# A change to a kernel

A Trainium2 kernel in raw Bass. Each change is traced through the code before it is run; then its result is given, and at the end why.

## The inputs

From the reference program:

~~~python
D_MODEL = 2048
BATCH = 1
SEQ = 512
DEPTH = 1
HEAD_DIM = 64
ATTN_HEADS = 16
ATTN_KV_HEADS = 4
ATTN_GROUP = ATTN_HEADS // ATTN_KV_HEADS
ATTN_WIDTH = ATTN_HEADS * HEAD_DIM
KV_WIDTH = ATTN_KV_HEADS * HEAD_DIM
WINDOW = 128
BLOCK = 128
RWKV_HEADS = 16
RWKV_HEAD_SIZE = 64
RWKV_WIDTH = RWKV_HEADS * RWKV_HEAD_SIZE
DECAY_RANK = 64
ICLR_RANK = 64
VRES_RANK = 32
GATE_RANK = 160
SHIFT_WIDTH = 3 * RWKV_WIDTH + DECAY_RANK + ICLR_RANK + GATE_RANK
FFN_HIDDEN = -(-8 * D_MODEL // (3 * 256)) * 256
IN_SPLITS = (ATTN_WIDTH, KV_WIDTH, KV_WIDTH, SHIFT_WIDTH, D_MODEL, D_MODEL)
N_IN = sum(IN_SPLITS)
NORM_EPS = 1e-5
LNX_EPS = 64e-5
kernel_name = 'hybrid_swa_sink_alibi_rwkv7_gated_swiglu'
_drawn_inputs = setup_inputs
def setup_inputs(seed: int = 0) -> dict:
    key = jax.random.key(seed)
    ks = jax.random.split(key, 32)
    L, D, C = DEPTH, D_MODEL, RWKV_WIDTH
    def nrm(k, shape, scale):
        return jax.random.normal(k, shape, jnp.float32) * scale
    def uni(k, shape, lo, hi):
        return jax.random.uniform(k, shape, jnp.float32, lo, hi)
    return {
        'x': nrm(ks[0], (BATCH, SEQ, D), 1.0),
        'norm_mix': 1.0 + nrm(ks[1], (L, D), 0.02),
        'norm_ffn': 1.0 + nrm(ks[2], (L, D), 0.02),
        'norm_final': 1.0 + nrm(ks[3], (D,), 0.02),
        'w_in': nrm(ks[4], (L, D, N_IN), D ** -0.5),
        'attn_sinks': nrm(ks[5], (L, ATTN_HEADS), 0.5),
        'tshift_mix': uni(ks[6], (L, SHIFT_WIDTH), 0.0, 1.0),
        'decay_up': nrm(ks[7], (L, DECAY_RANK, C), 0.1 * DECAY_RANK ** -0.5),
        'decay_bias': uni(ks[8], (L, C), -5.0, 1.0),
        'iclr_up': nrm(ks[9], (L, ICLR_RANK, C), 0.1 * ICLR_RANK ** -0.5),
        'iclr_bias': nrm(ks[10], (L, C), 0.1),
        'gate_up': nrm(ks[11], (L, GATE_RANK, C), GATE_RANK ** -0.5),
        'k_k': 0.85 + nrm(ks[12], (L, C), 0.05),
        'k_a': 1.0 + nrm(ks[13], (L, C), 0.05),
        'r_k': nrm(ks[14], (L, RWKV_HEADS, RWKV_HEAD_SIZE), 0.1),
        'lnx_w': 1.0 + nrm(ks[15], (L, C), 0.02),
        'lnx_b': nrm(ks[16], (L, C), 0.02),
        'vres_down': nrm(ks[17], (L - 1, D, VRES_RANK), D ** -0.5),
        'vres_mix': uni(ks[18], (L - 1, VRES_RANK), 0.0, 1.0),
        'vres_up': nrm(ks[19], (L - 1, VRES_RANK, C), VRES_RANK ** -0.5),
        'vres_bias': 1.0 + nrm(ks[20], (L - 1, C), 0.1),
        'w_branch_attn': nrm(ks[21], (L, ATTN_WIDTH, D), ATTN_WIDTH ** -0.5),
        'w_branch_rwkv': nrm(ks[22], (L, C, D), C ** -0.5),
        'w_out': nrm(ks[23], (L, D, D), D ** -0.5),
        'ffn_gate': nrm(ks[24], (L, D, FFN_HIDDEN), D ** -0.5),
        'ffn_up': nrm(ks[25], (L, D, FFN_HIDDEN), D ** -0.5),
        'ffn_down': nrm(ks[26], (L, FFN_HIDDEN, D), FFN_HIDDEN ** -0.5),
    }
def setup_inputs(seed=0):
    import zlib
    import numpy as np
    out = dict(_drawn_inputs(seed))
    spreads = {}
    factors = {'norm_mix': 4.288,
     'norm_ffn': 13.488,
     'norm_final': 25.405,
     'attn_sinks': 154.244,
     'decay_up': 22.786,
     'iclr_up': 4.41,
     'iclr_bias': 4.307,
     'k_k': 45.403,
     'k_a': 3.442,
     'lnx_w': 64.0,
     'lnx_b': 64.0}
    for name, (base, spread) in spreads.items():
        noise = np.random.default_rng([zlib.crc32(name.encode()), seed]).standard_normal(out[name].shape)
        drawn = base * np.exp(spread * noise) if base else spread * noise
        out[name] = __import__('jax').numpy.asarray(drawn.astype(out[name].dtype))
    for name, factor in factors.items():
        out[name] = (out[name] * factor).astype(out[name].dtype)
    return out
~~~

## The kernel

This version passes the check below. Parts that the changes do not touch are left out, as marked.

~~~python
import math
from contextlib import ExitStack
import numpy as np
import concourse.bass as bass
from concourse import mybir
P = 128
D_MODEL, T_SEQ = 2048, 512
KD = D_MODEL // P
HEADS, HD = 16, 64
KV_HEADS = 4
GROUP = HEADS // KV_HEADS
WIDTH = HEADS * HD
# ... lines 13 to 46 left out
CHUNK_F = 512
CHUNKS = FFN_HIDDEN // CHUNK_F
# ... lines 49 to 60 left out
S_PAIR = 16 * 2 * 4
# ... lines 62 to 94 left out
PARTS = ("u2", "u3", "c22", "c12", "hid1", "c21", "hid2", "t2", "t1", "sa", "sb")
DOWN_PARTS = ("u2", "u3", "c22", "c12", "c21")
LAST_PARTS = ("p7", "p5", "u2")
def part(j, name, a=1):
    if j < CHUNKS:
        return (j * len(PARTS) + PARTS.index(name)) * 2 + a + 1
    names = LAST_PARTS if j == LAST else DOWN_PARTS
    first = CHUNKS * len(PARTS) + (j - CHUNKS) * len(DOWN_PARTS)
    return (first + names.index(name)) * 2 + a + 1
# ... lines 104 to 126 left out
    before = len(EARLY) * HK + len(LATE) + sum(len(PRODUCTS) * n // 2 for n in GROUP_PAIRS[:g])
# ... lines 128 to 148 left out
def build_layer(nc, xT, w_slots, w_ups, w_gu, w_down, norms, pair_cst, low_mu,
# ... lines 150 to 153 left out
    MUL, ADD, SUB = ALU.mult, ALU.add, ALU.subtract
    V, A, PE = nc.vector, nc.scalar, nc.tensor
# ... lines 156 to 230 left out
    S, SA = rw("S", [P]), rw("SA", [P])
# ... lines 232 to 263 left out
    u2buf, u3buf, c22buf = (place(at, n, [2, CHUNK_F])
                            for at, n in ((176, "u2buf"), (180, "u3buf"), (184, "c22buf")))
# ... lines 266 to 280 left out
    with ExitStack() as ctx:
        def sem(name):
            return ctx.enter_context(nc.semaphore(name))
# ... lines 284 to 297 left out
        sq_used = sem("sq_used")
        ms_ready, rms_ready = sem("ms_ready"), sem("rms_ready")
        h_hi_ready, h_lo_ready = sem("h_hi_ready"), sem("h_lo_ready")
        low_ready, shifted = sem("low_ready"), sem("shifted")
        vt_done, vtok_ready = sem("vt_done"), sem("vtok_ready")
        scores_done, stats_ready, exp_done = sem("scores_done"), sem("stats_ready"), sem("exp_done")
        probs_ready, pt_done, pt_read = sem("probs_ready"), sem("pt_done"), sem("pt_read")
        pv_done, pv_read = sem("pv_done"), sem("pv_read")
        yatt_stored = sem("yatt_stored")
        ups_loaded = [sem(f"ups_loaded{s}") for s in range(2)]
        cp_ready, ups_done, up_read = sem("cp_ready"), sem("ups_done"), sem("up_read")
        cum_ready, exps_ready = sem("cum_ready"), sem("exps_ready")
        ksq_ready, kn_done, kn_read, kn_root = (
            sem("ksq_ready"), sem("kn_done"), sem("kn_read"), sem("kn_root"))
        prep_ready, bonus_done, bonus_read = sem("prep_ready"), sem("bonus_done"), sem("bonus_read")
        tok_done, tok_read, g_done, g_read = (
            sem("tok_done"), sem("tok_read"), sem("g_done"), sem("g_read"))
        xb_read = sem("xb_read")
        l_read = sem("l_read")
        ln_done, ln_read, lv_done, lv_read = (
            sem("ln_done"), sem("ln_read"), sem("lv_done"), sem("lv_read"))
        x_done, x_read, w1_done, w1_read = (
            sem("x_done"), sem("x_read"), sem("w1_done"), sem("w1_read"))
        p2_done, p2_seen, p2_read = sem("p2_done"), sem("p2_seen"), sem("p2_read")
        join_w_done, join_x_done, join_done = sem("join_w_done"), sem("join_x_done"), sem("join_done")
        join_w_read, join_x_read, join_read = sem("join_w_read"), sem("join_x_read"), sem("join_read")
        g_seen, join_seen = sem("g_seen"), sem("join_seen")
        spread_ready, spread_done, base_ready = (
            sem("spread_ready"), sem("spread_done"), sem("base_ready"))
        m1_done, rhs_ready, m2_done, u_ready = (
            sem("m1_done"), sem("rhs_ready"), sem("m2_done"), sem("u_ready"))
        m3_done, s_ready, sa_ready = sem("m3_done"), sem("s_ready"), sem("sa_ready")
        y_done, y_read = sem("y_done"), sem("y_read")
        var_done, var_read, var_root = sem("var_done"), sem("var_read"), sem("var_root")
        y_fin, y_stored = sem("y_fin"), sem("y_stored")
        gate_ready, gate_stored = sem("gate_ready"), [sem(f"gate_stored{s}") for s in range(2)]
        yb_hi, attn_lo, rwkv_lo, rows_free = sem("yb_hi"), sem("attn_lo"), sem("rwkv_lo"), sem("rows_free")
        gin_loaded = [sem(f"gin_loaded{s}") for s in range(2)]
        attn_half, merge_read = sem("attn_half"), sem("merge_read")
        mrg_ready, m_hi_ready, m_lo_ready = sem("mrg_ready"), sem("m_hi_ready"), sem("m_lo_ready")
        xin_loaded = [sem(f"xin_loaded{s}") for s in range(2)]
        bank_read = sem("bank_read")
        x2_ready, x2sq_ready, acc_ready = sem("x2_ready"), sem("x2sq_ready"), sem("acc_ready")
        h_raw_ready, s_sums_ready = sem("h_raw_ready"), sem("s_sums_ready")
        s_hi_ready, s_lo_ready = sem("s_hi_ready"), sem("s_lo_ready")
        x2_turned, xt_stored, x2_moved = sem("x2_turned"), sem("xt_stored"), sem("x2_moved")
        block_loaded = {11: rows_loaded[0:2], 12: rows_loaded[2:4], 22: rows_loaded[4:6],
                        21: rows_loaded[6:8]}
        rows_before = {11: 48, 12: 48, 22: 32, 21: 32}
        sums_ready, t2_added = sem("sums_ready"), [sem(f"t2_added{h}") for h in range(2)]
# ... lines 348 to 355 stand in the diff
        added = {b: sem(f"added{b}") for b in block_at}
        fin1_loaded, gin_before = sem("fin1_loaded"), 8 * KD
        fin0_loaded = {22: gin_loaded[0], 12: gin_loaded[1], 11: xin_loaded[0], 21: xin_loaded[1]}
        fin_ready, fin_squared, fin_turned, resid_copied = (
            sem("fin_ready"), sem("fin_squared"), sem("fin_turned"), sem("resid_copied"))
        tail_mean, tail_root = sem("tail_mean"), sem("tail_root")
        tail_inverse, tail_spread, scale_copied = sem("tail_inverse"), sem("tail_spread"), sem("scale_copied")
        pool_out, out_ready, out_stored = sem("pool_out"), sem("out_ready"), sem("out_stored")
        heads = [slice(e * HD, e * HD + HD) for e in range(2)]
        time_half = [slice(h * HALF_T, (h + 1) * HALF_T) for h in range(2)]
        bank_a, bank_b, bank_c, bank_d = (R[0], R[1]), (R[4], R[5]), (dense[0], dense[1]), (R[2], R[3])
        def blocks(j):
            return wblock if depth(j) == HK else tight
        def block_pieces(j, b, h, into):
            up, bottom = (b % 10) - 1, b // 10 - 1
            if j < CHUNKS:
                tiles = w_gu[2 * CT * j + up:2 * CT * (j + 1) + up - 1:2]
                rows = slice((bottom * HK + h * HK // 2) * P, (bottom * HK + (h + 1) * HK // 2) * P)
                return [(wblock[into][:, :, h * HK // 2 * P:(h + 1) * HK // 2 * P],
                         tiles[:, :, rows].rearrange("m p n -> p m n"))]
            pieces = []
            for k, count, tile in down_parts(j, b, h):
                first = tile // FG * KD + CT * (2 * ((j - CHUNKS) % 2) + up)
                rows = slice(tile % FG * P, (tile % FG + count) * P)
                pieces.append((blocks(j)[into][:, :, k * P:(k + count) * P],
                               w_down[first:first + CT][:, :, rows].rearrange("m p n -> p m n")))
            return pieces
        def block_wait(engine, j, b, k):
            h = 2 * k // HK
            engine.wait_ge(block_loaded[b][h], rows_before[b] + 16 * block_dmas(j, b, h))
        def sum_rows(n, b):
            half, cols = b // 10 - 1, (2 * n + b % 10 - 1) * CHUNK_F
            return sum_dram[2 * half:2 * half + 2][:, :, cols:cols + CHUNK_F].rearrange("m p c -> p m c")
        def out_rows(m0, m1, h):
            return out[m0:m1, :, time_half[h]].rearrange("k p t -> p k t")
        def out_tiles(m0, m1, h):
            return resid[m0 // CT][:, m0 % CT:m0 % CT + m1 - m0, time_half[h]]
        def resid_of(m):
            return resid[m // CT][:, m % CT, :]
        def rows_of(j, buf, a):
            if j >= CHUNKS:
                return buf[:, a, :]
            return buf[:].rearrange("p x (c s n) -> p (x c) s n", s=2, n=P)[:, :, a, :]
        def like_rows(j, ap):
            return ap[:] if j >= CHUNKS else ap[:].rearrange("p (c n) -> p c n", n=P)
        def bank_of(j, product):
            if product in (6, 4):
                return bank_b
            if product in (5, 3):
                return bank_d
# ... lines 406 to 440 left out
        def _(sp):
# ... lines 442 to 495 left out
                    load(index(i, 2, MERGE0 + u))
                    sp.wait_ge(merge_read, m - 1)
                    sp.dma_start(gin[u][:], gates_dram[bass.ds(m * 2, 2)].rearrange("k p t -> p k t")
                                 ).then_inc(gin_loaded[u], 16)
            for s in range(2):
                load(index(0, 2, OUT0 + s))
            sp.wait_ge(m_lo_ready, KD)
            for m in range(2):
                sp.dma_start(xin[m][:], xT[m]).then_inc(xin_loaded[m], 16)
            with sp.Fori(1, KD // 2) as i:
                for u in range(2):
                    m = i * 2 + u
                    load(index(i, 2, OUT0 + u))
                    sp.wait_ge(x2_ready, m - 1)
                    sp.dma_start(xin[u][:], xT[m]).then_inc(xin_loaded[u], 16)
            def load_block(j, b):
                for h in range(2):
                    for into, src in block_pieces(j, b, h, b):
                        sp.dma_start(into, src).then_inc(block_loaded[b][h], 16)
            def store_s(j, product, piece, stored):
                cols = s_dram[S_ROWS[product]][:, 4 * j * CHUNK_F:4 * (j + 1) * CHUNK_F]
                placed = cols.rearrange("i (x q n) -> q i x n", q=4, n=32)
                for q in range(4):
                    sp.dma_start(placed[q], piece[32 * q:32 * (q + 1), :].rearrange("i (x n) -> i x n", n=32)
                                 ).then_inc(stored, 16)
            def load_s(j, product):
                if j not in range(CHUNKS - 1, LAST - 1, 2):
                    return
                g = (j - CHUNKS + 1) // 2
                count = GROUP_PAIRS[g]
                sp.wait_ge(item_done, after(j, product))
                cols = s_dram[S_ROWS[product]][:, 32 * g * HALF_T:4 * (8 * g + count) * HALF_T]
                found = cols.rearrange("i (x b n) -> b i x n", b=4, n=P)
                for b in range(4):
                    into = S_raw[product][32 * b:32 * (b + 1), 0:count, :]
                    sp.dma_start(into.rearrange("i k (s n) -> i (k s) n", n=P), found[b]
                                 ).then_inc(s_loaded[product], 16)
            sp.wait_ge(tile_done, DOWN0 - 1)
            load_block(0, 11)
            sp.wait_ge(tile_done, DOWN0)
            load_block(0, 12)
            load_block(0, 22)
            load_block(0, 21)
            def move_x2(m):
                rows = sum_dram[:].rearrange("t p c -> (t p) c").rearrange(
                    "(b i) (m q n) -> m q i b n", i=32, q=4, n=32)
                turned = x2_dram[m].rearrange("(q i) (b n) -> q i b n", i=32, n=32)
                for q in range(4):
                    sp.dma_start(rows[m, q], turned[q]).then_inc(x2_moved, 16)
            for j in range(LAST):
# ... lines 546 to 553 stand in the diff
                    for b in (22, 12, 11, 21):
                        sp.wait_ge(added[b], 16 * (PASSES - 2))
# ... lines 556 to 571 stand in the diff
                    move_x2(2 * j - 1)
                sp.wait_ge(ring_lo_ready, after(j, 5))
                load_block(j + 1, 11)
                load_s(j, 5)
                load_s(j, 6)
                load_s(j, 2)
                sp.wait_ge(sums_ready, sum_of(j, 4, depth(j) - 1))
                load_block(j + 1, 12)
                sp.wait_ge(ring_lo_ready, after(j, 3))
                load_block(j + 1, 22)
                load_s(j, 3)
                sp.wait_ge(ring_lo_ready, after(j, 4))
                load_block(j + 1, 21)
                load_s(j, 4)
            for b in (22, 12, 11, 21):
                sp.wait_ge(added[b], 16 * (PASSES - 1))
                for a in range(2):
                    sp.dma_start(fin0[b][a][:], sum_rows(0, b)[:, a, :]).then_inc(fin0_loaded[b], 16)
            for h in range(2):
                for m0, m1 in OUT_PARTS[h]:
                    if m1 <= POOL_TILES[h]:
                        sp.wait_ge(pool_out, m1)
                    else:
                        sp.wait_ge(out_ready, h * (KD - POOL_TILES[0]) + m1 - POOL_TILES[h])
                    sp.dma_start(out_rows(m0, m1, h), out_tiles(m0, m1, h)).then_inc(out_stored, 16)
            sp.wait_ge(out_stored, 16 * (len(OUT_PARTS[0]) + len(OUT_PARTS[1]) + len(POOL_PARTS)))
        @block.gpsimd
        def _(pool):
            def low_part(ix):
                n, s, _ = ix
                pool.wait_ge(hi_ready, n + 1)
                piece = SLOT // LOW_PIECES
                for i in range(LOW_PIECES):
                    at = slice(i * piece, (i + 1) * piece)
                    done = nc.gpsimd.tensor_tensor(wlo[s][:, at], raw[s][:, at],
                                                   whi[s][:, at].bitcast(f32), SUB)
                done.then_inc(lo_ready, 1)
            pool.wait_ge(lo_ready, 3)
            with pool.Fori(1, MERGE0 // 2) as i:
                for u in range(2):
                    low_part(index(i, 2, 1 + u))
            assert MERGE0 % 2
            low_part(index(0, 2, MERGE0))
            low_part(index(0, 2, MERGE0 + 1))
            pool.wait_ge(rwkv_lo, SPLIT_ROW - PAIRS)
            for k in range(SPLIT_ROW, KD - 1):
                pool.wait_ge(yb_hi, k + 1)
                nc.gpsimd.tensor_tensor(H_lo[:, k, :], ystage[:, k, :], H_hi[:, k, :].bitcast(f32), SUB
                                        ).then_inc(rwkv_lo, 1)
            with pool.Fori(1, (DOWN0 - MERGE0) // 2) as i:
# ... lines 622 to 627 left out
            for j in range(STEPS):
                if j > CHUNKS:
                    pool.wait_ge(c_ready, part(j - 1, "c21"))
                    add_sums(j - 1, 21, u3buf)
# ... lines 632 to 635 left out
                if CHUNKS <= j < LAST:
                    if j == CHUNKS:
                        pool.wait_ge(x2_moved, 16 * 4 * KD)
                    pool.wait_ge(c_ready, part(j, "c22"))
                    add_sums(j, 22, c22buf)
                    pool.wait_ge(c_ready, part(j, "c12"))
                    add_sums(j, 12, u2buf)
                    pool.wait_ge(c_read, copied(j, "c11"))
                    add_sums(j, 11, c22buf)
# ... lines 645 to 652 left out
        def _(act):
# ... lines 654 to 919 left out
            def silu_gate2(j, a):
                act.wait_ge(c_ready, part(j, "c21", a))
                A.activation(rows_of(j, u3buf, a), rows_of(j, u3buf, a), ACT.Silu,
                             scale=rstd[:, 2 + a:3 + a]).then_inc(c_read, 1)
            def sums_of_a(j, a):
                act.wait_ge(item_done, after(j, 2))
                act.wait_ge(added[22], 16 * (j - CHUNKS + 1))
                copy(c22buf[:, a, :], bank_of(j, 1)[a][:]).then_inc(c_read, 1)
# ... lines 928 to 948 left out
                                 ).then_inc(fin_squared, 1)
            def turned_fin(n, b):
                act.wait_ge(fin_turned, TURNED.index((n, b)) + 1)
                banks = fin_bank(n, b)
                half, r = time_half[b // 10 - 1], 2 * n + b % 10 - 1
                if n == 0:
                    for c in range(CT):
                        done = copy(resid[r][:, c, half], banks[c // 2][:, time_half[c % 2]],
                                    norm_g[:, 2, CT * r + c:CT * r + c + 1])
                else:
                    for i in range(2):
                        done = copy(resid[r][:, 2 * i:2 * i + 2, half],
                                    banks[i][:].rearrange("p (c t) -> p c t", c=2))
                done.then_inc(resid_copied, 1)
            for j in range(STEPS):
                seam = 0 < j <= CHUNKS
                down = j >= CHUNKS
                last = j == LAST
                steps_of = range(depth(j))
                for k in steps_of:
                    if j or k >= 4:
                        ring_high(j, 1, k)
                    for e in events(j, k):
                        if seam and e in (6, 7):
                            silu_gate2(j - 1, e - 6)
                if last:
                    A.activation(root_first, ident[:, 0:1], ACT.Sqrt)
                for k in steps_of:
                    ring_high(j, 7, k)
                    if j == 0 and k == 5:
                        s_late(5)
                    if j == 0 and k == 4:
                        act.wait_ge(ms_ready, 2)
                        A.activation(rstd, rstd, ACT.Sqrt).then_inc(rms_ready, 1)
                for k in steps_of:
                    ring_high(j, 5, k)
                    if j == 0 and k == 4:
                        s_late(2)
                        store_x2(KD - 1)
                    split_s(j, 5, k)
                for k in steps_of:
                    ring_high(j, 6, k)
                    if j == 0 and k == 2:
                        s_late(3)
                    if j == 0 and k == 6:
                        s_late(4)
                    split_s(j, 6, k)
                    for e in events(j, k):
                        if e in (4, 5):
                            act.wait_ge(item_done, after(j, 1))
                            if seam:
                                act.wait_ge(s57_stored, S_PAIR * j)
                            elif j:
                                act.wait_ge(added[12], 16 * (j - CHUNKS))
                            copy(rows_of(j, u2buf, e - 4), like_rows(j, bank_of(j, 1)[e - 4])
                                 ).then_inc(c_read, 1)
                    if last and k == 0:
                        square_fin(0, 22)
                    if last and k == 2:
                        square_fin(0, 12)
                for k in steps_of:
                    ring_high(j, 2, k)
                    if last and k == 0:
                        square_fin(0, 11)
                    if last and k == 2:
                        turned_fin(0, 22)
                    if last and k == 4:
                        square_fin(0, 21)
                    if last and k == 5:
                        turned_fin(0, 12)
                for k in steps_of:
                    ring_high(j, 3, k)
                    split_s(j, 3, k)
                    if not down and k in (3, 4):
                        silu_gate1(j, k - 3)
                    if last and k == 2:
                        turned_fin(0, 11)
                    if last and k == 5:
                        square_fin(1, 22)
                for k in steps_of:
                    ring_high(j, 4, k)
                    split_s(j, 4, k)
                    for e in events(j, k):
                        if down and not last and e in (5, 6):
                            sums_of_a(j, e - 5)
                    if last and k == 0:
                        turned_fin(0, 21)
                    if last and k == 2:
                        square_fin(1, 11)
                    if last and k == 4:
                        turned_fin(1, 22)
            square_fin(1, 12)
            turned_fin(1, 11)
            def tail_sqrt(h):
                act.wait_ge(tail_mean, h + 1)
                A.activation(tail_ms[h], tail_ms[h], ACT.Sqrt).then_inc(tail_root, 1)
            def scale_for_pool(h):
                act.wait_ge(tail_spread, 2 * h + 2)
                copy(tail_scale[:, time_half[h]], R[3 + 2 * h][:, 0:HALF_T]).then_inc(scale_copied, 1)
            tail_sqrt(0)
            scale_for_pool(0)
            square_fin(1, 21)
            turned_fin(1, 12)
            tail_sqrt(1)
# ... lines 1053 to 1058 left out
        def _(dve):
# ... lines 1060 to 1062 left out
            def fence():
                V.drain()
# ... lines 1065 to 1067 left out
            def first_low(s, q):
# ... lines 1069 to 1073 left out
                V.tensor_tensor(wlo[s][:, at], raw[s][:, at], whi[s][:, at].bitcast(f32), SUB
# ... lines 1075 to 1079 left out
            for q in range(4):
                first_low(0, q)
                for k in range(4 * q, 4 * q + 4):
                    dve.wait_ge(h_hi_ready, k + 1)
                    V.scalar_tensor_tensor(H_lo[:, k, :], X[:, k, :], norm_g[:, 0, k:k + 1],
                                           H_hi[:, k, :].bitcast(f32), MUL, SUB).then_inc(h_lo_ready, 1)
# ... lines 1086 to 1092 left out
            V.tensor_tensor(wlo[0][:], raw[0][:], whi[0][:].bitcast(f32), SUB).then_inc(lo_ready, 1)
# ... lines 1094 to 1116 left out
            def shift(dst, mu, scratch=tmp1):
                fence()
                cur, prev = proj[:, 1:T_SEQ + 1], proj[:, 0:T_SEQ]
                V.tensor_tensor(scratch[:], prev, cur, SUB)
# ... lines 1121 to 1125 left out
            for g in range(STAGES):
# ... lines 1127 to 1135 left out
                def stats(d, e):
# ... lines 1137 to 1156 left out
                    V.tensor_tensor(sinkexp[s][:], sinks_e, rowmax[s][:], SUB).then_inc(stats_ready, 1)
# ... lines 1158 to 1182 left out
            def block_constants():
# ... lines 1184 to 1188 left out
                for level in range(BASE_LEVELS):
                    fence()
                    part = second_halves(upper[:], level)
                    V.tensor_tensor(part, part, masks_f32[:, P + level * HALF:P + (level + 1) * HALF]
# ... lines 1193 to 1207 left out
            for i in range(PAIRS // 2):
                for u in range(2):
# ... lines 1210 to 1235 left out
                    V.tensor_tensor(by_block(csum[:]), by_block(csum[:]),
                                    middle[:].unsqueeze(2).to_broadcast([P, NB, P]), SUB)
# ... lines 1238 to 1241 left out
                    V.tensor_tensor(zn, by_block(csum[:]), by_block(grow[:]), SUB).then_inc(cum_ready, 1)
                    V.tensor_scalar(tmp2[:], icl[:], 1.0, col(C_KA), SUB, MUL)
# ... lines 1244 to 1361 left out
                    if p == PAIRS - 1:
                        for k in range(PAIRS):
                            dve.wait_ge(yb_hi, k + 1)
                            V.tensor_tensor(H_lo[:, k, :], att_rows[k][:], H_hi[:, k, :].bitcast(f32), SUB
# ... lines 1366 to 1368 left out
                    def rwkv_low(k, row):
                        dve.wait_ge(yb_hi, k + 1)
                        V.tensor_tensor(H_lo[:, k, :], row, H_hi[:, k, :].bitcast(f32), SUB
# ... lines 1372 to 1389 left out
            with dve.Fori(0, KD // 2) as i:
                for u in range(2):
# ... lines 1392 to 1401 left out
                    V.tensor_tensor(tile_of(M_lo, m), mrg[u][:], tile_of(M_hi, m).bitcast(f32), SUB
# ... lines 1403 to 1417 left out
            def s_three(k):
                dve.wait_ge(h_raw_ready, k + 1)
                V.tensor_tensor(S_raw[7][:, k, :], S_raw[1][:, k, :], S_raw[5][:, k, :], SUB)
            def s_sums(k):
# ... lines 1422 to 1425 left out
                V.tensor_tensor(S_raw[6][:, k, :], S_raw[5][:, k, :], S_raw[1][:, k, :], SUB)
                fence()
                V.tensor_tensor(S_raw[3][:, k, :], S_raw[2][:, k, :], S_raw[6][:, k, :], SUB
                                ).then_inc(s_sums_ready, 1)
            def s_early_low(k, products=EARLY):
                for product in products:
# ... lines 1432 to 1434 left out
                    V.tensor_tensor(S_lo[product][:, k, :], S_raw[product][:, k, :],
                                    S_hi[product][:, k, :].bitcast(f32), SUB).then_inc(s_lo_ready, 1)
            def of_tile(j, b, k):
                return blocks(j)[b][:, :, k * P:(k + 1) * P]
            def ring_low(j, product, k):
                w = item_of(j, product, k)
                dve.wait_ge(ring_hi_ready, w + 1)
                V.tensor_tensor(ring_lo[w % RING][:], of_tile(j, source[product], k),
                                ring_hi[w % RING][:].bitcast(f32), SUB).then_inc(ring_lo_ready, 1)
# ... lines 1444 to 1451 left out
                    s_early_low(m - HK)
                turn_x2(m)
            ring_low(0, 1, 0)
            ring_low(0, 1, 1)
            residual(KD - 1)
            ring_low(0, 1, 2)
            ring_low(0, 1, 3)
            s_sums(HK - 1)
            s_early_low(HK - 1, EARLY[:1])
            def t_one(j, k):
                block_wait(dve, j, 12, k)
                V.tensor_tensor(of_tile(j, 11, k), of_tile(j, 12, k), of_tile(j, 11, k), SUB
                                ).then_inc(sums_ready, 1)
            def t_three(j, k):
                block_wait(dve, j, 22, k)
                V.tensor_tensor(of_tile(j, 12, k), of_tile(j, 22, k), of_tile(j, 12, k), SUB
                                ).then_inc(sums_ready, 1)
            def t_four(j, k):
                block_wait(dve, j, 21, k)
                V.tensor_tensor(of_tile(j, 21, k), of_tile(j, 12, k), of_tile(j, 21, k), SUB
                                ).then_inc(sums_ready, 1)
            def s_late_low(place_of, product):
                dve.wait_ge(s_hi_ready, len(EARLY) * HK + place_of + 1)
                V.tensor_tensor(S_lo[product][:], S_raw[product][:], S_hi[product][:].bitcast(f32), SUB
                                ).then_inc(s_lo_ready, 1)
            def hidden1(j, a):
                dve.wait_ge(c_read, copied(j, "silu1", a))
                piece = rows_of(j, u2buf, a)
                V.scalar_tensor_tensor(piece, piece, rstd[:, a:a + 1], like_rows(j, bank_of(j, 2)[a]), MUL, MUL
                                       ).then_inc(c_ready, 1)
            def c_lower1(j, a):
                dve.wait_ge(item_done, after(j, 4))
                fence()
                piece = rows_of(j, u3buf, a)
                V.tensor_tensor(piece, piece, like_rows(j, bank_b[a]), SUB).then_inc(c_ready, 1)
            def hidden2(j, a):
                dve.wait_ge(c_read, copied(j, "silu2", a))
                piece = rows_of(j, c22buf, a)
                V.scalar_tensor_tensor(piece, piece, rstd[:, 2 + a:3 + a], rows_of(j, u3buf, a), MUL, MUL
                                       ).then_inc(c_ready, 1)
            def turn_hidden(into, hidden, half):
                fence()
                V.transpose(into[:, half, :], hidden[:, half, :]).then_inc(c_ready, 1)
            def s_of_hidden(j, i):
                if i == 0:
                    fence()
                    V.tensor_tensor(u2buf[:, 0, :], u3buf[:, 0, :], u3buf[:, 1, :], ADD).then_inc(c_ready, 1)
                if i == 1:
                    V.tensor_tensor(u2buf[:, 1, :], c22buf[:, 0, :], u3buf[:, 0, :], SUB).then_inc(c_ready, 1)
                if i == 2:
# ... lines 1502 to 1510 stand in the diff
                    return
                dve.wait_ge(s_hi_ready, split_count(*found))
                left, pairs = found[1], slice(2 * found[2], 2 * found[2] + 2)
                V.tensor_tensor(S_lo[left][:, pairs, :], S_raw[left][:, pairs, :],
                                S_hi[left][:, pairs, :].bitcast(f32), SUB).then_inc(s_lo_ready, 1)
            def add_to(piece, other, op=ADD):
                return V.tensor_tensor(piece, piece, other, op)
            for j in range(STEPS):
                seam = 0 < j <= CHUNKS
                down = j >= CHUNKS
                last = j == LAST
                n = depth(j)
                for k in range(n):
                    if j or k >= 4:
                        ring_low(j, 1, k)
                    if j == 0 and k == 5:
                        s_early_low(HK - 1, EARLY[1:])
                        add_x2_square(KD - 1)
                        t_one(0, 0)
                    if j == 0 and k == 6:
                        t_one(0, 1)
                        t_one(0, 2)
                    if j == 0 and k == 7:
                        for tile in range(3, 7):
                            t_one(0, tile)
                        fence()
                        t_three(0, 0)
                    if j:
                        t_one(j, k)
                    if j and k >= n - 2:
                        fence()
                        t_three(j, k - n + 2)
                    for e in events(j, k):
                        if j and e in (3, 4):
                            c_lower1(j - 1, e - 3)
                for k in range(n):
                    ring_low(j, 7, k)
                    if j == 0 and k == 0:
                        t_one(0, 7)
                        fence()
# ... lines 1551 to 1558 stand in the diff
                                        ).then_inc(ms_ready, 1)
                    if j == 0 and k == 7:
                        s_late_low(0, 5)
                    if j == 0 and k == 6:
                        dve.wait_ge(rms_ready, 2)
                        V.reciprocal(rstd, rstd)
                for k in range(n):
                    ring_low(j, 5, k)
                    if j == 0 and k == 2:
                        turn_x2(KD - 1)
                    if k:
                        s_low(j, 5, k - 1)
# ... lines 1571 to 1581 stand in the diff
                        dve.wait_ge(fin1_loaded, 64)
                        add_to(fin1[21][a], bank_of(j, 7)[a][:])
                        add_to(fin1[22][a], bank_of(j, 7)[a][:]).then_inc(c_ready, 1)
# ... lines 1585 to 1592 stand in the diff
                        dve.wait_ge(item_done, after(j, 5))
                        fence()
                        add_to(fin1[22][k - 2], bank_d[k - 2][:]).then_inc(c_ready, 1)
                for k in range(n):
                    ring_low(j, 2, k)
                    if k == 0:
                        s_low(j, 6, n - 1)
                    if j == 0 and k == 0:
                        s_late_low(3, 4)
                    if k in (1, 2):
                        fence()
                        t_four(j, k - 1)
                    for e in events(j, k):
                        if e in (3, 4):
                            dve.wait_ge(item_done, after(j, 6))
                            dve.wait_ge(c_read, copied(j, "p1", e - 3))
                            add_to(rows_of(j, u2buf, e - 3), like_rows(j, bank_b[e - 3])).then_inc(c_ready, 1)
# ... lines 1610 to 1616 stand in the diff
                                            like_rows(j, bank_of(j, 7)[e - 5]), ADD).then_inc(c_ready, 1)
# ... lines 1618 to 1624 stand in the diff
                                dve.wait_ge(xt_stored, 16 * KD)
                            fence()
                            for a in range(2):
                                V.tensor_tensor(rows_of(j, c22buf, a), rows_of(j, u3buf, a),
                                                like_rows(j, bank_d[a]), ADD).then_inc(c_ready, 1)
                    if last and k == 4:
                        fence()
                        for a in range(2):
                            add_to(fin1[12][a], u2buf[:, a, :])
                    if last and k == 5:
                        for a in range(2):
                            add_to(fin1[21][a], u2buf[:, a, :])
                for k in range(n):
                    ring_low(j, 3, k)
                    if k:
                        s_low(j, 3, k - 1)
                    if k + 2 < n:
                        fence()
                        t_four(j, k + 2)
                    if last and k == 0:
                        for a in range(2):
                            add_to(fin1[22][a], u2buf[:, a, :]).then_inc(fin_ready, 1)
                    if last and k in (2, 3):
                        dve.wait_ge(item_done, after(j, 2))
                        add_to(fin1[11][k - 2], bank_of(j, 1)[k - 2][:]).then_inc(fin_ready, 1)
                for k in range(n):
                    ring_low(j, 4, k)
                    s_low(j, *((4, k - 1) if k else (3, n - 1)))
                    if last and k in (2, 3):
                        dve.wait_ge(item_done, after(j, 3))
                        fence()
                        add_to(fin1[12][k - 2], bank_d[k - 2][:]).then_inc(fin_ready, 1)
                    for e in events(j, k):
                        if not last and e in (3, 4):
                            dve.wait_ge(item_done, after(j, 3))
                            fence()
                            add_to(rows_of(j, u2buf, e - 3), like_rows(j, bank_d[e - 3])).then_inc(c_ready, 1)
                        if not down and e in (5, 6):
                            fence()
                            hidden1(j, e - 5)
            def tail_average(h):
                dve.wait_ge(fin_squared, 14 + 2 * h)
                V.tensor_reduce(tail_ms[h], ssq[:, 2 * h:2 * h + 2, :], AX, ADD)
                fence()
                V.tensor_scalar(tail_ms[h], tail_ms[h], 1.0 / D_MODEL, NORM_EPS, MUL, ADD
                                ).then_inc(tail_mean, 1)
            def tail_invert(h):
                dve.wait_ge(tail_root, h + 1)
                V.reciprocal(tail_ms[h], tail_ms[h]).then_inc(tail_inverse, 1)
            def scale_out(h, m0, m1):
# ... lines 1675 to 1687 left out
            for a in range(2):
                add_to(fin1[21][a], bank_b[a][:], SUB).then_inc(fin_ready, 1)
# ... lines 1690 to 1696 left out
        def _(pe):
# ... lines 1698 to 2059 left out
            for j in range(LAST):
                n, seam = depth(j), 0 < j <= CHUNKS
                if j:
                    pe.wait_ge(c_ready, part(j - 1, "u3"))
# ... lines 2064 to 2074 left out
                if seam:
                    pe.wait_ge(c_ready, part(j - 1, "hid1"))
# ... lines 2077 to 2081 left out
                else:
                    pe.wait_ge(c_ready, part(j - 1, "c12"))
                s_wait(j, 5)
                gate_up_items(j, 5, range(n))
                if j:
                    pe.wait_ge(c_ready, part(j - 1, "c21"))
# ... lines 2088 to 2096 left out
                pe.wait_ge(c_ready, part(j, "c22"))
# ... lines 2098 to 2114 left out
            pe.wait_ge(c_ready, part(LAST - 1, "u3"))
# ... lines 2116 to 2118 left out
            pe.wait_ge(c_ready, part(LAST - 1, "c12"))
            gate_up_items(LAST, 5, range(n))
            pe.wait_ge(c_ready, part(LAST - 1, "c21"))
            gate_up_items(LAST, 6, range(4))
            pe.wait_ge(c_ready, part(LAST, "p7"))
# ... lines 2124 to 2136 left out
            pe.wait_ge(c_ready, part(LAST, "p5"))
# ... lines 2138 to 2145 left out
            pe.wait_ge(c_ready, part(LAST, "u2"))
# ... lines 2147 to 2241 left out
~~~

## The check

Each version is built for the chip and then run in the instruction-level simulator with its race detector on. The run must end, and the outputs must be finite and agree with the reference within bounds. A version can fail by a data race, a semaphore race, a deadlock, NaN or inf, wrong values, a read of memory that it has not written, or a refusal by the build. The simulator fills memory that was never written with NaN and refuses most reads of bytes that still belong to an earlier tile. The race detector takes semaphore waits and drains, with what follows from them, as order. Queue order serves between TensorE's matmuls and transposes, except in the row-tile case below; on another engine it does not order a compute instruction's write after an earlier compute instruction's read, whatever the distance. It also counts as data races, when nothing orders them, two engines on one PSUM bank and 32-partition quadrant, reads included; two matmuls from different row tiles of one tiling mode into one bank and quadrant; and two Pool instructions in which different Q7 cores both read or both write the same 16 partitions, the cores being counted from each operand's start partition. A wait on an engine's compute instruction covers its earlier compute instructions. Most reads of SBUF or PSUM bytes last written under another tensor's name are refused, padding included.

## Change 1, to the kernel above

~~~diff
--- before.py
+++ after.py
@@ -348,8 +348,8 @@
         ring_hi_ready, ring_lo_ready, item_done = (
             sem("ring_hi_ready"), sem("ring_lo_ready"), sem("item_done"))
         c_ready, c_read = sem("c_ready"), sem("c_read")
-        s12_stored, s57_stored, s64_stored, s3_stored = (
-            sem("s12_stored"), sem("s57_stored"), sem("s64_stored"), sem("s3_stored"))
+        s12_stored, s57_stored, s6_stored, s43_stored = (
+            sem("s12_stored"), sem("s57_stored"), sem("s6_stored"), sem("s43_stored"))
         s_loaded = {1: first_raw[0], 7: first_raw[1], 5: cst_loaded, 6: norms_loaded, 2: att_loaded,
                     4: rw_loaded, 3: ups_loaded[0]}
         s_before = {1: 16, 7: 16, 5: 16, 6: 16, 2: 48, 4: 48, 3: 8 * PAIRS}
@@ -546,8 +546,8 @@
                 if j in (CHUNKS - 1, CHUNKS + 1):
                     sp.wait_ge(s12_stored, S_PAIR * (j - 1))
                     sp.wait_ge(s57_stored, S_PAIR * (j - 1))
-                    sp.wait_ge(s64_stored, S_PAIR * (j - 1))
-                    sp.wait_ge(s3_stored, S_PAIR // 2 * (j - 1))
+                    sp.wait_ge(s6_stored, S_PAIR // 2 * (j - 1))
+                    sp.wait_ge(s43_stored, S_PAIR * (j - 1))
                 load_s(j, 1)
                 load_s(j, 7)
                 if j == LAST - 1:
@@ -556,16 +556,17 @@
                         sp.dma_start(fin1_buf[b][:], sum_rows(1, b)).then_inc(fin1_loaded, 16)
                 if 0 < j <= CHUNKS:
                     sp.wait_ge(c_ready, part(j - 1, "t2"))
-                    store_s(j - 1, 4, u3buf[:, 1, :], s64_stored)
+                    store_s(j - 1, 4, u3buf[:, 1, :], s43_stored)
                     sp.wait_ge(c_ready, part(j - 1, "t1"))
                     store_s(j - 1, 2, c22buf[:, 1, :], s12_stored)
                     store_s(j - 1, 1, c22buf[:, 0, :], s12_stored)
                     sp.wait_ge(c_ready, part(j - 1, "sa"))
                     store_s(j - 1, 5, u2buf[:, 0, :], s57_stored)
                     store_s(j - 1, 7, u2buf[:, 1, :], s57_stored)
-                    sp.wait_ge(c_ready, part(j - 1, "sb"))
-                    store_s(j - 1, 6, u3buf[:, 0, :], s64_stored)
-                    store_s(j - 1, 3, c22buf[:, 1, :], s3_stored)
+                    sp.wait_ge(c_ready, part(j - 1, "sb", 0))
+                    store_s(j - 1, 6, u3buf[:, 0, :], s6_stored)
+                    sp.wait_ge(c_ready, part(j - 1, "sb", 1))
+                    store_s(j - 1, 3, u3buf[:, 1, :], s43_stored)
                 if 1 <= j <= HK:
                     sp.wait_ge(xt_stored, 16 * KD)
                     move_x2(2 * j - 2)
@@ -1502,9 +1503,9 @@
                     fence()
                     V.tensor_tensor(u3buf[:, 0, :], u2buf[:, 0, :], c22buf[:, 0, :], SUB).then_inc(c_ready, 1)
                 if i == 3:
-                    dve.wait_ge(s12_stored, S_PAIR * (j + 1))
-                    fence()
-                    V.tensor_tensor(c22buf[:, 1, :], c22buf[:, 1, :], u3buf[:, 0, :], SUB).then_inc(c_ready, 1)
+                    dve.wait_ge(s43_stored, S_PAIR * j + S_PAIR // 2)
+                    fence()
+                    V.tensor_tensor(u3buf[:, 1, :], c22buf[:, 1, :], u3buf[:, 0, :], SUB).then_inc(c_ready, 1)
             def s_low(j, product, k):
                 found = refill(j, product, k)
                 if found is None:
@@ -1551,8 +1552,6 @@
                         t_three(0, 1)
                     if k + 2 < n:
                         t_three(j, k + 2)
-                    if seam and k in (1, 2):
-                        hidden2(j - 1, k - 1)
                     if j == 0 and k == 1:
                         dve.wait_ge(ss_done, 2)
                         V.tensor_scalar(rstd, R[2][:, 0:4], 1.0 / D_MODEL, NORM_EPS, MUL, ADD
@@ -1571,11 +1570,13 @@
                     if j == 0 and k == 7:
                         s_late_low(1, 2)
                     if seam and k in (0, 1):
-                        turn_hidden(u3buf, c22buf, k)
+                        hidden2(j - 1, k)
                     if seam and k in (2, 3):
-                        turn_hidden(c22buf, u2buf, k - 2)
-                    if seam and k in (4, 5, 6):
-                        s_of_hidden(j - 1, k - 4)
+                        turn_hidden(u3buf, c22buf, k - 2)
+                    if seam and k in (4, 5):
+                        turn_hidden(c22buf, u2buf, k - 4)
+                    if seam and k in (6, 7):
+                        s_of_hidden(j - 1, k - 6)
                     if last and k in (2, 3):
                         a = k - 2
                         dve.wait_ge(item_done, after(j, 7))
@@ -1585,8 +1586,8 @@
                 for k in range(n):
                     ring_low(j, 6, k)
                     s_low(j, *((6, k - 1) if k else (5, n - 1)))
-                    if seam and k == 1:
-                        s_of_hidden(j - 1, 3)
+                    if seam and k in (0, 1):
+                        s_of_hidden(j - 1, 2 + k)
                     if j == 0 and k == 5:
                         s_late_low(2, 3)
                     if last and k in (2, 3):
@@ -1610,7 +1611,8 @@
                         if not last and e in (5, 6):
                             fence()
                             if seam:
-                                dve.wait_ge(s64_stored, S_PAIR * j)
+                                dve.wait_ge(s6_stored, S_PAIR // 2 * j)
+                                dve.wait_ge(s43_stored, S_PAIR * j)
                             elif j:
                                 dve.wait_ge(added[21], 16 * (j - CHUNKS))
                             V.tensor_tensor(rows_of(j, u3buf, e - 5), rows_of(j, u2buf, e - 5),
@@ -1618,7 +1620,6 @@
                         if not last and e == 7:
                             if seam:
                                 dve.wait_ge(s12_stored, S_PAIR * j)
-                                dve.wait_ge(s3_stored, S_PAIR // 2 * j)
                             elif j:
                                 dve.wait_ge(added[11], 16 * (j - CHUNKS))
                             else:
~~~

### Trace

1. The diff, hunk by hunk.
 - Semaphores: `s64_stored` and `s3_stored` become `s6_stored` and `s43_stored`.
 - SP, steps `CHUNKS - 1` and `CHUNKS + 1`: the waits before `load_s` use the new counts.
 - SP stores: product 4 counts on `s43_stored`. Product 6 goes after `part(.., "sb", 0)`. Product 3 goes after `"sb", 1` and is read from `u3buf[:, 1, :]`.
 - `s_of_hidden` i=3: writes `u3buf[:, 1, :]` after a wait on `s43_stored`.
 - DVE product 7 loop: `hidden2` leaves k=1,2.
 - DVE product 5 loop: `hidden2` at k=0,1, transposes at k=2..5, sums 0 and 1 at k=6,7.
 - DVE product 6 loop: sums 2 and 3 at k=0,1.
 - DVE product 2 loop: the u3buf guard waits on `s6_stored` and `s43_stored`; the c22buf guard drops `s3_stored`.

2. Constants. FFN_HIDDEN is 22*256 = 5632, so CHUNKS = 11. A chunk holds 2 pairs, 22 in all. `load_s` uses a stride of 8 pairs per group, which gives groups of 8, 8 and 6. The seam steps are 1..11. Step 11 is a down step of the first group with depth 8, so k=6 and k=7 exist on every seam step and no sum is dropped.

3. Order of the c_ready counts. PARTS ends with c21, hid2, t2, t1, sa, sb, two each. The new DVE order is hidden2 twice, transpose into u3 twice, transpose into c22 twice, sums 0,1, sums 2,3. `part(j,"sb",0)` = (11j+10)*2+1 is sum 2 and `"sb",1` is sum 3. The DVE's next c_ready increments, the u2 ones, come in the product 2 loop. The names still match.

4. Store counts. `store_s` makes 4 DMAs of 16, that is 64. `s6_stored` gains 64 a chunk and `s43_stored` gains 128. At SP step 10, chunks 0..8 have been issued: 9*64 and 9*128 are what the waits ask. At step 12 it is 11 chunks, again equal. Can the wait for `S_PAIR * j + S_PAIR // 2` be met by a wrong set? For chunk 0 it is 64: only product 4 of chunk 0 has been issued, because product 3 needs sb 1. For chunk 5 it is 704 = 5*128+64, the total issued at that time. For chunk 10 it is 1344, the same. Every DMA must be complete, so no partial mixture meets it.

5. Does that wait hang? Product 4 is stored by SP after t2, which DVE signals at product 5 k=3, well before sum 3 at product 6 k=1. On step 10 SP first waits for items through product 7 in `load_s`; the printed PE waits before products 5 and 6 name c_ready parts only up to c21. No cycle appears.

6. DVE hazards among the hidden buffers. `hidden2` waits for silu2 and multiplies c22buf by u3buf. `turn_hidden(u3buf, c22buf)` fences before it overwrites u3buf. The second pair fences before it overwrites c22buf. Sum 0 fences, then writes `u2buf[:, 0]` after the transposes have read it. Sum 1 writes `u2buf[:, 1]`; its readers and inputs lie before sum 0's drain. Sum 2 fences before it writes `u3buf[:, 0]`, read by sums 0 and 1. Sum 3 fences, reads that result, and writes `u3buf[:, 1]` after product 4's store has been counted. The value is still c22[1] - u3[0]. All operands are fp32 in SBUF on Vector.

7. Later overwrites by DVE. The u3buf write at events 5,6 waits for 64*j and 128*j, covering stores 6, 4 and 3. The c22buf write at event 7 waits for `s12_stored`; product 3 no longer reads c22buf, so the dropped wait leaves no DMA uncovered there.

8. Overwrites by another engine. ACT in the product 6 loop runs `copy(rows_of(j, u2buf, e - 4), ...)` for e = 4,5, after `item_done` for product 1 and `s57_stored` at 128*j. Sum 2 reads `u2buf[:, 0, :]`. Does the s57 wait cover that read? The stores of products 5 and 7 are issued after sa, which is sum 1. Sum 2 comes after sum 1, so the count says nothing about it.

9. Do the written bytes overlap? For j < CHUNKS, `rows_of` with a=0 takes every other 128 columns, which includes `u2buf[:, 0, 0:128]` and `[256:384]`. At j=11 it takes `u2buf[:, 0, :]` whole. Both overlap sum 2's read.

10. The remaining order must come through the ring. ACT at product 6 k=4 has passed `ring_high(j, 6, 4)`, which reuses a slot of `w % RING`. RING's value and the wait inside `ring_high` are left out. The printed prologue gives a hint: four items go ahead (`if j or k >= 4`, and `ring_low(0, 1, 0..3)`), which fits a ring of 4. With 4 slots, reuse at k=4 requires item (6,0) to be finished, hence `ring_low(j, 6, 0)`.

11. Before the change, sum 2 stood at product 5 k=6, followed by `ring_low(j, 5, 7)` and `ring_low(j, 6, 0)`. Slot reuse at (6,4) therefore covered it. Now the DVE order is `ring_low(j, 6, 0)`, `s_low`, then sum 2, then `ring_low(j, 6, 1)`. The increment ACT depends on at k=4 precedes sum 2. The first ring increment after sum 2 is (6,1), which reaches ACT only at k=5, after the e=4 copy has been issued, taking event e to fall at k=e for depth 8.

12. Could another chain close it? `item_done` after product 1 is older. SP's sb waits lead to stores 6 and 3, on which ACT does not wait. PE's wait before product 6 is c21, older than hid2. `s_low` adds nothing on ordinary seam steps. The Trainium skill's overview describes engines as independent unless a semaphore stands between them, so ACT's write and DVE's read of `u2buf[:, 0]` are unordered from step 1 on.

13. Weighing. Counts, names, values and deadlock close. The one open access is ACT's e=4 copy into u2buf against sum 2's read, a write after read across engines, present on every seam step. It rests on a four-slot ring, suggested by the printed prologue, and on event placement, both in lines left out. The forecast is a data race.

Verdict before the run: it fails with a data race (chance of passing: 30 in 100).

### Result

The version failed with a data race.

~~~text
RaceCondition: Single-core race (core 0)
WRITE(u2buf_200) without proper synchronization with prior op READ(u2buf_200) which is DVE instruction #1416, but this WRITE is only synchronized with DVE instructions through #1415.
Prior Instruction I-9179 : DVE TensorTensor out=[dt.float32@u3buf_201_set:[[1024, 128], [1, 512]]] in=[dt.float32@u2buf_200_set:[[1024, 128], [1, 512]], dt.float32@c22buf_202_set:[[1024, 128], [1, 512]]] op=AluOpType.subtract  update:S[c_ready]++1
Current Instruction I-3425 : ACT Activation wait:S[s57_stored]>=128 out=[dt.float32@u2buf_200_set:[[1024, 128], [256, 4], [1, 128]]] in=[dt.float32@dense0_set:[[512, 128], [1, 512]], 0, 1, 0] func=ActivationFunctionType.Copy  update:S[c_read]++1
~~~

## Trying a fix

Steps 8 to 11 found it. DVE #1416 is sum 2 reading `u2buf[:, 0, :]`; I-3425 is ACT's a=0 copy at j=1, waiting `s57_stored>=128`, ordered only through #1415. ACT must also wait for `"sb", 0`, which keeps the new schedule.

~~~diff
--- before.py
+++ after.py
@@ -999,4 +999,5 @@
                             act.wait_ge(item_done, after(j, 1))
                             if seam:
+                                act.wait_ge(c_ready, part(j - 1, "sb", 0))
                                 act.wait_ge(s57_stored, S_PAIR * j)
                             elif j:
~~~

Sum 2's own increment now precedes both ACT copies on every seam step, and the `s57_stored` wait still covers the stores. What sum 2 needs from ACT (earlier ring items, splits and silu2) is issued before these copies, so the wait should close no cycle. Sum 3 never reads `u2buf`, and its buffers have guards in the product 2 loop. Remaining risk lies in left-out events and in a later race that this one hid; the printed counts outweigh it. Chance of passing: 85 in 100.

The patched version passed the check.

The run confirms that the added wait closes the reported pair and that no later race was hidden behind it; the patched version was not run on a chip. The patch cures the fault by tying the ACT copies to sum 2's own increment. The new schedule stays whole; ACT gives up only the freedom to copy before sum 2. Issuing sum 2 before `ring_low(j, 6, 0)` is another likely place, resting on left-out ring lines.

## Why change 1 failed

The deciding rule is the check's: a write on another engine must be ordered after the earlier read by waits, directly or through a chain of them. The Trainium skill's overview also says engines run independently unless a semaphore orders them. In the first kernel `ring_low(j, 5, 7)` and `ring_low(j, 6, 0)` followed sum 2, so ring progress likely protected the same copy. A chip has the same hazard; whether it would corrupt values was not tested.

The trace in hindsight. Steps 8 to 11 decided it, and the run bears out their conclusion. The counts in step 4 and the c_ready place of sum 2 in step 3, on which the patch rests, recount correctly.

Steps 10 and 11 rested on a guessed ring of four slots and on events falling at k=e, both in left-out lines. The result agrees with the conclusion but prints neither value. Step 2's depth of 8 was likewise unseen. The pass of the patched version settles for the simulator that the store counts and the later waits of steps 4, 5 and 7 hold.

To carry over. When a buffer's reader is moved later on one engine, recheck each other engine that overwrites the buffer: find the increment it really waits on, store counts and ring progress included, and see whether it is still issued after the moved read.
